# A change to a kernel

A Trainium2 kernel in Tile. Each change is traced through the code before it is run; then its result is given, and at the end why.

## The inputs

From the reference program:

~~~python
D_MODEL = 1024
BATCH = 1
SEQ = 2048
DEPTH = 1
CONV_WIDTH = 256
CONV_GROUPS = 4
DW_CONV_LEN = 31
GDN_HEADS = 4
GDN_HEAD_DIM = 64
GDN_WIDTH = GDN_HEADS * GDN_HEAD_DIM
GDN_SHORT_CONV = 4
GDN_CHUNK = 64
DIFF_HEADS = 4
DIFF_QK_DIM = 64
DIFF_V_DIM = 2 * DIFF_QK_DIM
DIFF_WIDTH = DIFF_HEADS * DIFF_V_DIM
MIX_WIDTH = CONV_WIDTH + GDN_WIDTH + DIFF_WIDTH
ATTN_BLOCK = 128
D_FF = -(-(8 * D_MODEL) // (3 * 256)) * 256
RMS_EPS = 1e-6
LN_EPS = 1e-5
IN_CONV = 2 * CONV_WIDTH
IN_GDN_QKV = 3 * GDN_WIDTH
IN_GDN_Z = GDN_WIDTH
IN_GDN_AB = 2 * GDN_HEADS
IN_DIFF_QK = DIFF_HEADS * 2 * DIFF_QK_DIM
IN_DIFF_V = DIFF_WIDTH
SPLIT_1 = IN_CONV
SPLIT_2 = SPLIT_1 + IN_GDN_QKV
SPLIT_3 = SPLIT_2 + IN_GDN_Z
SPLIT_4 = SPLIT_3 + IN_GDN_AB
SPLIT_5 = SPLIT_4 + IN_DIFF_QK
SPLIT_6 = SPLIT_5 + IN_DIFF_QK
IN_WIDTH = SPLIT_6 + IN_DIFF_V
kernel_name = 'hymba_style_conv_gdn_diffattn_block'
_first_inputs = setup_inputs
_narrow_inputs = setup_inputs
~~~

The reference program's inputs, by name, type and shape:

~~~text
x: float32 [1, 2048, 1024]
norm1_g: float32 [1, 1024]
w_in: float32 [1, 1024, 3080]
conv_dw_w: float32 [1, 31, 256]
conv_dw_b: float32 [1, 256]
conv_ln_g: float32 [1, 256]
conv_ln_b: float32 [1, 256]
gdn_conv_w: float32 [1, 4, 768]
gdn_a_log: float32 [1, 4]
gdn_dt_bias: float32 [1, 4]
gdn_norm_w: float32 [1, 64]
diff_lambda: float32 [1, 4, 64]
diff_subln_w: float32 [1, 128]
w_out: float32 [1, 1024, 1024]
norm2_g: float32 [1, 1024]
w_ffn_in: float32 [1, 1024, 5632]
w_ffn_out: float32 [1, 2816, 1024]
final_norm_g: float32 [1024]
~~~

## The kernel

This version passes the check below. Parts that the changes do not touch are left out, as marked.

~~~python
from contextlib import ExitStack
import numpy as np
import concourse.bass as bass
import concourse.tile as tile
from concourse import mybir
from concourse.masks import make_identity
from concourse._compat import with_exitstack
F32 = mybir.dt.float32
F32R = mybir.dt.float32r
AF = mybir.ActivationFunctionType
ALU = mybir.AluOpType
AX = mybir.AxisListType
PSUM = bass.MemoryType.PSUM
DRAM = bass.MemoryType.DRAM
P = 128
S = 2048
D = 1024
KD = D // P
U = 512
NU = S // U
TU = U // P
IN_W = 3080
H = 4
C = 64
DFF = 2816
NF = DFF // P
WS = 1024
SLOPES = [2.0 ** (-2 * (i + 1)) for i in range(H)]
NEG = -1e30
COL_CONV = 0
COL_QKV = 512
COL_Z = 1280
COL_DQ = 1544
COL_DK = 2056
COL_DV = 2568
def bcast(ap, n):
    return ap.unsqueeze(len(ap.shape)).to_broadcast(list(ap.shape) + [n])
@with_exitstack
def body(ctx: ExitStack, tc: tile.TileContext, x, norm1_g, w_in, conv_dw_w, conv_dw_b,
# ... lines 40 to 42 left out
    V, G, A, T = nc.vector, nc.gpsimd, nc.scalar, nc.tensor
    dbg = dbg or {}
    xf = x.rearrange("b s d -> (b s) d")
    of = out.rearrange("b s d -> (b s) d")
    dram = ctx.enter_context(tc.tile_pool(name="dram", bufs=1, space=DRAM))
    yT = dram.tile([D, S], F32, name="yT", tag="yT")
    qs = dram.tile([2, H, P, S], F32, name="qs", tag="qs")
    ks = dram.tile([2, H, P, S], F32, name="ks", tag="ks")
    vs = dram.tile([2, S, 512], F32, name="vs", tag="vs")
    gL = [dram.tile([H, U, C], F32, name=f"gL{u}", tag=f"gL{u}") for u in range(NU)]
    gT = [dram.tile([2, 2, H, 8, 32, 32], F32, name=f"gT{u}", tag=f"gT{u}") for u in range(NU)]
    const = ctx.enter_context(tc.tile_pool(name="const", bufs=1))
    ident = const.tile([P, P], F32, name="ident", tag="ident")
    make_identity(nc, ident)
    def cst(shape, name):
        return const.tile(shape, F32, name=name, tag=name)
# ... lines 59 to 61 left out
    def rsqrt_v(pool, name, x, n):
        y = pool.tile([P, n], F32, name=f"{name}y", tag=f"rsy{n}", bufs=1)
        t = pool.tile([P, n], F32, name=f"{name}t", tag=f"rst{n}", bufs=1)
        yi, ti = y.bitcast(mybir.dt.int32), t.bitcast(mybir.dt.int32)
        V.tensor_scalar(ti, x.bitcast(mybir.dt.int32), 1, None, op0=ALU.logical_shift_right)
        V.tensor_scalar(yi, ti, -1.0, magic, op0=ALU.mult, op1=ALU.add)
        for _ in range(3):
            V.scalar_tensor_tensor(t, y, -0.5, y, op0=ALU.mult, op1=ALU.mult)
            V.tensor_tensor(t, t, x, op=ALU.mult)
            V.scalar_tensor_tensor(y, t, 1.5, y, op0=ALU.add, op1=ALU.mult)
        return y
    def rsqrt(out_, in_, n):
        G.tensor_tensor(out_, in_, nhalf[:, :n], op=ALU.pow)
    wpool = ctx.enter_context(tc.tile_pool(name="wpool", bufs=1))
    wcount = [0]
    def hp(n=4000):
        return tc.high_priority(offset=n)
    def load_w(src, a, b, leng=None):
        i = wcount[0]
        wcount[0] += 1
        raw = wpool.tile([P, WS], F32, name=f"wr{i}", tag="wraw", bufs=2)
        wh = wpool.tile([P, WS], F32R, name=f"wh{i}", tag="wh", bufs=3)
        wl = wpool.tile([P, WS], F32R, name=f"wl{i}", tag="wl", bufs=3)
# ... lines 85 to 93 left out
    def w_in_pieces(c0, n):
        v = w_in[0].rearrange("(k p) c -> p k c", p=P)
        ks_ = ((0, 4), (4, 8)) if n <= 256 else ((0, 3), (3, 6), (6, 8))
        return [(a, load_w(v[:, a:b, c0:c0 + n], b - a, n)) for a, b in ks_]
    def w_col_piece(w, c0):
        return load_w(w[0].rearrange("(k p) c -> p k c", p=P)[:, :, c0:c0 + P], KD, P)
    def mm3(ps, lh, ll, rh, rl, start, stop):
        T.matmul(ps, lhsT=lh, rhs=rh, start=start, stop=False)
        T.matmul(ps, lhsT=lh, rhs=rl, start=False, stop=False)
        T.matmul(ps, lhsT=ll, rhs=rh, start=False, stop=stop)
    gctx = ctx.enter_context(ExitStack())
    gd = gctx.enter_context(tc.tile_pool(name="gd", bufs=1, side="right"))
    p1ctx = ExitStack()
    p1 = p1ctx.enter_context(tc.tile_pool(name="p1", bufs=1))
    ps_tp = gctx.enter_context(tc.tile_pool(name="ps_tp", bufs=2, space=PSUM, side="right"))
    ps_sc = gctx.enter_context(tc.tile_pool(name="ps_sc", bufs=1, space=PSUM, side="right"))
    ps_ga = p1ctx.enter_context(tc.tile_pool(name="ps_ga", bufs=2, space=PSUM))
    ps_mm = p1ctx.enter_context(tc.tile_pool(name="ps_mm", bufs=2, space=PSUM))
    x0 = [p1.tile([P, D], F32, name=f"x1_0_{tt}", tag="x1", bufs=2) for tt in range(2)]
    x0 += [gd.tile([P, D], F32, name=f"x1_0_{tt + 2}", tag=("kq2", "kd")[tt]) for tt in range(2)]
    with hp(20000):
        nc.sync.dma_start(x0[0], xf[0:P, :])
        g1b = p1.tile([P, D], F32, name="g1b", tag="g1b")
        nc.sync.dma_start(g1b, norm1_g.to_broadcast([P, D]))
        for tt in range(1, TU):
            nc.sync.dma_start(x0[tt], xf[tt * P:(tt + 1) * P, :])
    stg = gd.tile([40, 256], F32, name="stg", tag="pr")
# ... lines 121 to 124 left out
    stq = gd.tile([4, 768], F32, name="stq", tag="L")
# ... lines 126 to 164 left out
    def tpt(name):
        return ps_tp.tile([P, 512], F32, name=name, tag="tp")
    def norm_unit(u, pool, src_tiles, gb, hts, tpf, tag):
        for tt in range(TU):
            xt = src_tiles[tt]
            ss = pool.tile([P, 1], F32, name=f"{tag}ss{u}_{tt}", tag="nss", bufs=2)
            s2 = pool.tile([P, 2], F32, name=f"{tag}s2{u}_{tt}", tag="ns2", bufs=2)
            for g in range(2):
                jk = tpf(f"{tag}j{u}_{tt}_{g}") if u else ps_ga.tile([P, 512], F32, name=f"{tag}j{u}_{tt}_{g}", tag="ga")
# ... lines 174 to 189 left out
    def x_tile8(ps, hts, piece):
        wh, wl = piece
        for k in range(KD):
            g, kk = k // 4, k % 4
            mm3(ps, wh[:, k, :], wl[:, k, :], hts[g][:, 0, kk, :], hts[g][:, 1, kk, :], k == 0, k == KD - 1)
    def y_tile(ps, hts, pieces, tt):
        ts_ = slice(tt * P, (tt + 1) * P)
        for k0, (wh, wl) in pieces:
            for i in range(wh.shape[1]):
                k = k0 + i
                g, kk = k // 4, k % 4
                mm3(ps, hts[g][:, 0, kk, ts_], hts[g][:, 1, kk, ts_], wh[:, i, :], wl[:, i, :], k == 0, k == KD - 1)
    def gdn_conv(u, ps, ft, qtok):
        ut = gd.tile([P, 3 + U], F32, name=f"ut{u}_{ft}", tag="ut", bufs=2)
# ... lines 204 to 207 left out
        c = gd.tile([P, U], F32, name=f"cc{u}_{ft}", tag="cc")
# ... lines 209 to 211 left out
        th = gd.tile([P, U], F32, name=f"th{u}_{ft}", tag="th")
# ... lines 213 to 215 left out
        for tt in range(TU):
            T.transpose(tp[:, tt * P:(tt + 1) * P], th[:, tt * P:(tt + 1) * P], ident)
        A.copy(qtok[:, :, ft * P:(ft + 1) * P], tp.rearrange("p (t c) -> p t c", t=TU))
    def gdn_scalars(u, abt, ss):
        def sm(name, n=16):
            return gd.tile([P, n], F32, name=f"{name}{u}", tag=name)
        def v3(t):
            return t.rearrange("p (t h) -> p t h", h=H)
# ... lines 224 to 239 left out
        V.tensor_tensor(v3(g), v3(p), nea.unsqueeze(1).to_broadcast([P, TU, H]), op=ALU.mult)
# ... lines 241 to 269 left out
        return dict(g=v3(g), be=v3(be), G=v3(Gc), c1=c1, c2=c2, c3=c3,
                    EGL=EGL.rearrange("p (t h c) -> p t h c", h=H, c=2))
    def gdn_unit(u, qtok, abt, zs):
        ss = gd.tile([P, TU, 8], F32, name=f"gss{u}", tag="gss")
        for tt in range(TU):
            jk = gd.tile([P, 512], F32, name=f"gjk{u}_{tt}", tag="th")
# ... lines 276 to 278 left out
        KQ2 = gd.tile([P, TU, 4, P], F32, name=f"kq2_{u}", tag="kq2")
        kdv = gd.tile([P, TU, 8, C], F32, name=f"kd{u}", tag="kd")
        LQ = gd.tile([P, 2, H, TU, C], F32, name=f"L{u}", tag="L")
        L = LQ[:, 0]
        QKT = LQ[:, 1]
        for tt in range(TU):
            qk = qtok[:, tt, 0:512].rearrange("p (h d) -> p h d", d=C)
            pr = gd.tile([P, 8, C], F32, name=f"pr{u}_{tt}", tag="pr")
            pg_ = gd.tile([P, 8, C], F32, name=f"prg{u}_{tt}", tag="prg")
# ... lines 288 to 291 left out
            kq1 = gd.tile([P, 2, 2, P], F32, name=f"kq1_{u}_{tt}", tag="kq1")
# ... lines 293 to 304 left out
            tg = gd.tile([P, H, C], F32, name=f"tg{u}_{tt}", tag="tg")
            V.tensor_tensor(tg, mT.unsqueeze(1).to_broadcast([P, H, C]), bcast(sc["g"][:, tt, :], C), op=ALU.mult)
            gr = ps_ga.tile([P, 512], F32, name=f"gr{u}_{tt}", tag="ga")
            T.matmul(gr[:, 0:256], lhsT=bones, rhs=tg.rearrange("p h c -> p (h c)"), start=True, stop=True)
            dd = gd.tile([P, 2, H, C], F32, name=f"dd{u}_{tt}", tag="dd")
            bm = gd.tile([P, H, C], F32, name=f"bm{u}_{tt}", tag="tg")
# ... lines 311 to 319 left out
            for hp in range(2):
                kk = ps_ga.tile([P, 512], F32, name=f"kk{u}_{tt}_{hp}", tag="ga")
# ... lines 322 to 330 left out
        Lg = gd.tile([64, 32, 32], F32, name=f"Lg{u}", tag="Lg")
        Tt = gd.tile([64, 32, 32], F32, name=f"Tt{u}", tag="Tt")
# ... lines 333 to 337 left out
        for j in range(31):
            n = 31 - j
            tm = gd.tile([64, 256], F32, name=f"tm{u}_{j}", tag="R")
# ... lines 341 to 347 left out
        T1 = gd.tile([P, H, TU, 32], F32, name=f"T1_{u}", tag="T1")
# ... lines 349 to 356 left out
        for tt in range(TU):
            yp = ps_ga.tile([P, 512], F32, name=f"yp{u}_{tt}", tag="ga")
# ... lines 359 to 364 left out
            ys = gd.tile([P, H, 32], F32, name=f"ys{u}_{tt}", tag="tg")
            for r0 in (0, 64):
                A.copy(ys[r0:r0 + 32], yp[r0:r0 + 32, 0:128].rearrange("p (h x) -> p h x", h=H))
            wp = ps_ga.tile([P, 512], F32, name=f"wp{u}_{tt}", tag="ga")
# ... lines 369 to 375 left out
        for tt in range(TU):
            op = ps_sc.tile([P, 512], F32, name=f"op{u}_{tt}", tag="o")
            for ch in range(2):
                cs = slice(ch * C, ch * C + C)
                kp = ps_sc.tile([P, 512], F32, name=f"kp{u}_{tt}_{ch}", tag="sc")
# ... lines 381 to 383 left out
                R = gd.tile([P, H, C], F32, name=f"R{u}_{tt}_{ch}", tag="R")
                V.tensor_tensor(R[cs], kdv[cs, tt, 4:8], kp[cs, 0:256].rearrange("p (h e) -> p h e", h=H), op=ALU.subtract)
                vp = ps_sc.tile([P, 512], F32, name=f"vp{u}_{tt}_{ch}", tag="sc")
# ... lines 387 to 389 left out
                vn = gd.tile([P, 256], F32, name=f"vn{u}_{tt}_{ch}", tag="vn")
# ... lines 391 to 397 left out
                dp = ps_sc.tile([P, 512], F32, name=f"dp{u}_{tt}_{ch}", tag="sc")
# ... lines 399 to 406 left out
            os_ = gd.tile([P, H, C], F32, name=f"os{u}_{tt}", tag="os")
# ... lines 408 to 410 left out
            so = gd.tile([P, H], F32, name=f"so{u}_{tt}", tag="so")
# ... lines 412 to 416 left out
            if u < NU - 1:
                tp = ps_ga.tile([P, 512], F32, name=f"ot{u}_{tt}", tag="ga")
# ... lines 419 to 423 left out
            yg = gd.tile([P, 2, P], F32, name=f"yg{u}_{tt}", tag="yg", bufs=2)
# ... lines 425 to 427 left out
    def conv_mixer(u, hc):
        acc = []
        acc2 = gd.tile([P, 2, U], F32, name=f"ca{u}", tag="Tt")
        for ct in range(2):
            a = acc2[:, ct, :]
            b = gd.tile([P, U], F32, name=f"cb{u}_{ct}", tag=("pr", "prg")[ct])
            A.activation(b, hc[:, ct, 0:U], AF.Identity, bias=cwT[:, ct, 31:32], scale=cwT[:, ct, 0:1])
            for j in range(1, 10):
                m = gd.tile([P, U], F32, name=f"cm{u}_{ct}_{j}", tag=("kq1", "dd")[j % 2])
                A.activation(m, hc[:, ct, j:j + U], AF.Copy, scale=cwT[:, ct, j:j + 1])
                G.tensor_tensor(b, b, m, op=ALU.add)
            V.tensor_scalar(a, hc[:, ct, 10:10 + U], cwT[:, ct, 10:10 + 1], None, op0=ALU.mult)
            for j in range(10 + 1, 31):
                V.scalar_tensor_tensor(a, hc[:, ct, j:j + U], cwT[:, ct, j:j + 1], a, op0=ALU.mult, op1=ALU.add)
            V.tensor_tensor(a, a, b, op=ALU.add)
            acc.append(a)
        xn = gd.tile([P, TU, 256], F32, name=f"cxn{u}", tag="Lg")
        for tt in range(TU):
            tp = ps_sc.tile([P, 512], F32, name=f"ctp{u}_{tt}", tag="o")
            for ct in range(2):
                T.transpose(tp[:, ct * P:(ct + 1) * P], acc[ct][:, tt * P:(tt + 1) * P], ident)
            st = gd.tile([P, 6], F32, name=f"cst{u}_{tt}", tag="cst", bufs=2)
            V.bn_stats(st, tp[:, 0:256])
            mv = gd.tile([P, 2], F32, name=f"cmv{u}_{tt}", tag="cmv", bufs=2)
            V.bn_aggr(mv, st)
            rs_ = gd.tile([P, 1], F32, name=f"crs{u}_{tt}", tag="crs", bufs=2)
            V.tensor_scalar_add(rs_, mv[:, 1:2], 1e-5)
            rsqrt(rs_, rs_, 1)
            V.tensor_scalar(xn[:, tt, :], tp[:, 0:256], mv[:, 0:1], rs_, op0=ALU.subtract, op1=ALU.mult)
        for ct in range(2):
            tp = ps_sc.tile([P, 512], F32, name=f"ctq{u}_{ct}", tag="o")
            for tt in range(TU):
                T.transpose(tp[:, tt * P:(tt + 1) * P], xn[:, tt, ct * P:(ct + 1) * P], ident)
            yl = acc[ct]
            A.activation(yl, tp, AF.Identity, bias=cwT[:, ct, 33:34], scale=cwT[:, ct, 32:33])
# ... lines 463 to 466 left out
    def ln1(u):
        xts = list(x0) if u == 0 else []
        for tt in range(TU if u else 0):
            xt = p1.tile([P, D], F32, name=f"x1_{u}_{tt}", tag="x1", bufs=2)
            nc.scalar.dma_start(xt, xf[u * U + tt * P:u * U + (tt + 1) * P, :])
            xts.append(xt)
        hts = [p1.tile([P, 2, 4, U], F32R, name=f"ht{u}_{g}", tag="ht", bufs=4) for g in range(2)]
        norm_unit(u, p1, xts, g1b, hts, tpt, "n")
        return hts
    nhts = ln1(0)
    for ct in range(2):
# ... lines 478 to 486 left out
    for u in range(NU):
        tok = slice(u * U, (u + 1) * U)
        hts = nhts
        def mmt(name):
            return ps_mm.tile([P, 512], F32, name=name, tag="mm")
        qtok = gd.tile([P, TU, 768], F32, name=f"qtok{u}", tag="qtok")
        for ft in range(6):
            ps = mmt(f"mq{u}_{ft}")
            x_tile8(ps, hts, w_col_piece(w_in, COL_QKV + ft * P))
            with hp(8000):
                gdn_conv(u, ps, ft, qtok)
        pc = w_in_pieces(COL_Z, 264)
        zs = gd.tile([P, TU, 256], F32, name=f"zs{u}", tag="zs", bufs=2)
        abt = gd.tile([P, TU, 8], F32, name=f"abt{u}", tag="abt")
        for tt in range(TU):
            ps = mmt(f"mz{u}_{tt}")
            y_tile(ps[:, 0:264], hts, pc, tt)
            with hp():
                V.tensor_copy(abt[:, tt, :], ps[:, 256:264])
                A.activation(zs[:, tt, :], ps[:, 0:256], AF.Tanh, scale=0.5)
                V.scalar_tensor_tensor(zs[:, tt, :], zs[:, tt, :], 1.0, ps[:, 0:256], op0=ALU.add, op1=ALU.mult)
        if u + 1 < NU:
            nhts = ln1(u + 1)
        gdn_unit(u, qtok, abt, zs)
        def conv_in():
            hc = gd.tile([P, 2, 30 + U], F32, name=f"hc{u}", tag="hc")
            G.tensor_copy(hc[:, :, 0:30], hist30)
            for ct in range(2):
                pg = mmt(f"mg{u}_{ct}")
                x_tile8(pg, hts, w_col_piece(w_in, COL_CONV + 256 + ct * P))
                tg_ = hc[:, ct, 30:30 + U]
                with hp():
                    A.activation(tg_, pg, AF.Tanh, scale=0.5)
                pv = mmt(f"mv{u}_{ct}")
                x_tile8(pv, hts, w_col_piece(w_in, COL_CONV + ct * P))
                with hp():
                    V.scalar_tensor_tensor(hc[:, ct, 30:30 + U], tg_, 1.0, pv, op0=ALU.add, op1=ALU.mult)
            G.tensor_copy(hist30, hc[:, :, U:U + 30])
            return hc
        for (col, dst, scl) in ((COL_DQ, qs, 0.125), (COL_DK, ks, 1.0)):
            for h in range(H):
                if True:
                    ps = mmt(f"ma{u}_{col}_{h}")
                    x_tile8(ps, hts, w_col_piece(w_in, col + h * P))
                    s_ = scl / SLOPES[h] if scl != 1.0 else 1.0
                    qh = p1.tile([P, U], F32R, name=f"qh{u}_{col}_{h}", tag="qe", bufs=4)
                    ql = p1.tile([P, U], F32R, name=f"ql{u}_{col}_{h}", tag="qe", bufs=4)
                    with hp():
                        if s_ == 1.0:
                            A.copy(qh, ps)
                            V.tensor_tensor(ql, ps, qh.bitcast(F32), op=ALU.subtract)
                        else:
                            A.mul(qh, ps, s_)
                            V.scalar_tensor_tensor(ql, ps, s_, qh.bitcast(F32), op0=ALU.mult, op1=ALU.subtract)
                    nc.scalar.dma_start(dst[0, h, :, tok], qh.bitcast(F32))
                    nc.scalar.dma_start(dst[1, h, :, tok], ql.bitcast(F32))
        for gi_ in range(2):
            pc = w_in_pieces(COL_DV + 256 * gi_, 256)
            for tt in range(TU):
                ps = mmt(f"mw{u}_{gi_}_{tt}")
                y_tile(ps[:, 0:256], hts, pc, tt)
                qe = p1.tile([P, 2, 256], F32R, name=f"ve{u}_{gi_}_{tt}", tag="qe", bufs=4)
                with hp():
                    A.copy(qe[:, 0], ps[:, 0:256])
                    V.tensor_tensor(qe[:, 1], ps[:, 0:256], qe[:, 0].bitcast(F32), op=ALU.subtract)
                t0 = u * U + tt * P
                nc.scalar.dma_start(vs[:, t0:t0 + P, gi_ * 256:(gi_ + 1) * 256].rearrange("l p c -> p l c"), qe.bitcast(F32))
        conv_mixer(u, conv_in())
    p1ctx.close()
    if dbg.get("stop") == 1:
        nc.scalar.dma_start(dbg["yT"][0:512], yT[0:512])
        nc.scalar.dma_start(dbg["qs"], qs)
        nc.scalar.dma_start(dbg["ks"], ks)
        nc.scalar.dma_start(dbg["vs"], vs)
        return
    class Rot:
        def __init__(self, shape, dt, *slots):
            self.shape, self.dt, self.slots, self.i = shape, dt, list(slots), 0
        def add(self, *slots):
            self.slots += slots
        def __call__(self, name):
            pool, tag = self.slots[self.i % len(self.slots)]
            self.i += 1
            return pool.tile(self.shape, self.dt, name=name, tag=tag, bufs=1)
    def slots(pool, tag, n):
        return [(pool, f"{tag}{i}") for i in range(n)]
    def bank(*b):
        return Rot([P, 512], F32, *b)
    p2ctx = ExitStack()
    at = p2ctx.enter_context(tc.tile_pool(name="at", bufs=1, reuse_waits="tile"))
    psl = ctx.enter_context(tc.tile_pool(name="psl", bufs=1, space=PSUM, reuse_waits="tile"))
    bl = slots(psl, "bl", 4)
    sct, ptt, pot = bank(bl[0], bl[1]), bank(bl[2]), bank(bl[3])
    def at1(shape, name):
        return at.tile(shape, F32, name=name, tag=name)
    dm = at1([P, S], "dm")
    G.iota(dm, pattern=[[1, S]], base=-(S - P), channel_multiplier=-1, allow_small_or_imprecise_dtypes=True)
    G.affine_select(dm, dm, pattern=[[-1, S]], compare_op=ALU.is_ge, fill=NEG, base=S - P, channel_multiplier=1)
    sw = at1([P, 1], "sw")
    nc.sync.dma_start(sw, diff_subln_w.rearrange("o e -> e o"), allow_slow_non_contiguous=True)
    V.tensor_scalar_mul(sw, sw, 0.8 * P ** 0.5)
    epsn = at1([P, 2], "epsn")
    V.memset(epsn, 1e-6 * P)
    lv = at.tile([P, 4, C], F32, name="lv", tag="ob", bufs=2)
    nc.sync.dma_start(lv.rearrange("p a b -> p (a b)"),
                      diff_lambda.rearrange("o a b -> o (a b)").to_broadcast([P, 4 * C]))
    lp = at.tile([P, 2, C], F32, name="lp", tag="on", bufs=2)
    V.tensor_tensor(lp, lv[:, 0::2, :], lv[:, 1::2, :], op=ALU.mult)
# ... lines 595 to 599 left out
    HALF = 1024
    def attn_scores(h, i, c, qq, kt_, ls):
        W = (i + 1) * P
        q0 = (i % 2) * P
        groups = []
        for h0 in range(0, W, HALF):
            w = min(HALF, W - h0)
            cuts = list(range(0, w, 512)) + [w]
            if len(cuts) > 2 and w % 512 == P:
                cuts[-2] -= P
            groups += [(h0 + a_, b_ - a_) for a_, b_ in zip(cuts, cuts[1:])]
        es = [at.tile([P, HALF], F32, name=f"e{h}_{i}_{c}_{x}", tag=f"e{c}", bufs=E0B if c == 0 else E1B)
              for x in range((W + HALF - 1) // HALF)]
        ng = len(groups)
        mx = at.tile([P, 6], F32, name=f"mx{h}_{i}_{c}", tag="mx", bufs=6)
        for gi_, (g0, w) in enumerate(groups):
            sp = sct(f"s{h}_{i}_{c}_{gi_}")
            x, k0 = g0 // HALF, g0 % HALF
            for l in range(2):
                T.matmul(sp[:, 0:w], lhsT=qq[c][:, l, q0:q0 + P], rhs=kt_[x][c][:, k0:k0 + w], start=l == 0, stop=l == 1)
            yield 2 * w / 2400, 0.2
            d0 = (15 - i) * P + g0
            V.tensor_tensor_reduce(out=es[x][:, k0:k0 + w], in0=sp[:, 0:w], in1=dm[:, d0:d0 + w],
                                   scale=1.0, scalar=-3.0e38 if gi_ == 0 else mx[:, gi_ - 1:gi_],
                                   op0=ALU.add, op1=ALU.max, accum_out=mx[:, gi_:gi_ + 1])
        V.tensor_scalar_mul(mx[:, 4:5], mx[:, ng - 1:ng], -SLOPES[h])
        if len(es) == 1:
            A.activation(es[0][:, 0:W], es[0][:, 0:W], AF.Exp, bias=mx[:, 4:5], scale=SLOPES[h], accum_out=ls)
        else:
            A.activation(es[0], es[0], AF.Exp, bias=mx[:, 4:5], scale=SLOPES[h], accum_out=ls)
            A.activation(es[1][:, 0:W - HALF], es[1][:, 0:W - HALF], AF.Exp, bias=mx[:, 4:5], scale=SLOPES[h],
                         accum_out=mx[:, 5:6])
            G.tensor_tensor(ls, ls, mx[:, 5:6], op=ALU.add)
        return es
    def attn_pair(h, j, qq, kt_, vt):
        ptile = []
        ls = at.tile([P, 2, 2], F32, name=f"ls{h}_{j}", tag="ls", bufs=4)
        for b_, i in enumerate((2 * j, 2 * j + 1)):
            W = (i + 1) * P
            es = []
            for c in range(2):
                es.append((yield from attn_scores(h, i, c, qq, kt_, ls[:, b_, c:c + 1])))
                yield 0, 0
            rl = at.tile([P, 1], F32, name=f"rl{h}_{i}", tag="rl", bufs=4)
            V.reciprocal(rl, ls[:, b_, 1:2])
            V.scalar_tensor_tensor(rl, ls[:, b_, 0:1], nlam, rl, op0=ALU.mult, op1=ALU.mult)
            for x, e0 in enumerate(es[0]):
                w = min(HALF, W - x * HALF)
                e1 = es[1][x]
                V.scalar_tensor_tensor(e0[:, 0:w], e1[:, 0:w], rl, e0[:, 0:w], op0=ALU.mult, op1=ALU.add)
            ptile.append(es[0])
        yield 0, 5
        po = pot(f"po{h}_{j}")
        for g in range(j + 1):
            pt = ptt(f"pt{h}_{j}_{g}")
            last = g == j
            n = 384 if last else 512
            for a in range(2):
                kt = 2 * g + a
                for b in range(2):
                    if last and a == 1 and b == 0:
                        continue
                    col = a * 256 + (0 if last and a == 1 else b * P)
                    T.transpose(pt[:, col:col + P], ptile[b][kt // 8][:, (kt % 8) * P:(kt % 8 + 1) * P], ident)
            yield n / 128 * 0.107, 0.2
            pp = at.tile([P, 2, 512], F32R, name=f"pp{h}_{j}_{g}", tag="pp", bufs=PPB)
            A.copy(pp[:, 0, 0:n], pt[:, 0:n])
            V.tensor_tensor(pp[:, 1, 0:n], pt[:, 0:n], pp[:, 0, 0:n].bitcast(F32), op=ALU.subtract)
            yield 0, 0.8
            for a in range(2):
                kt = 2 * g + a
                if last and a == 1:
                    o_, pc = po[:, P:2 * P], slice(256, 384)
                else:
                    o_, pc = po[:, 0:256], slice(a * 256, a * 256 + 256)
                vh, vl = vt[kt // 4][:, 0, kt % 4, :], vt[kt // 4][:, 1, kt % 4, :]
                T.matmul(o_, lhsT=vh, rhs=pp[:, 0, pc], start=kt == 0, stop=False, skip_group_check=True)
                T.matmul(o_, lhsT=vh, rhs=pp[:, 1, pc], start=False, stop=False, skip_group_check=True)
                T.matmul(o_, lhsT=vl, rhs=pp[:, 0, pc], start=False, stop=last and a == 1,
                         skip_group_check=True)
            yield n / 128 * 0.16, 0
        ob = at.tile([P, 256], F32, name=f"ob{h}_{j}", tag="ob", bufs=2)
        V.tensor_copy(ob, po[:, 0:256])
        return h, j, ls, ob
    def attn_finish(h, j, ls, ob):
        to = ptt(f"to{h}_{j}")
        for b in range(2):
            T.transpose(to[:, b * P:(b + 1) * P], ob[:, b * P:(b + 1) * P], ident)
        yield 0.22, 2
        so = at.tile([P, 2], F32, name=f"aso{h}_{j}", tag="aso", bufs=2)
        l2 = at.tile([P, 2], F32, name=f"al2{h}_{j}", tag="al2", bufs=2)
        on = at.tile([P, 2, P], F32, name=f"on{h}_{j}", tag="on", bufs=2)
        for b in range(2):
            A.activation(on[:, b, :], to[:, b * P:(b + 1) * P], AF.Square, accum_out=so[:, b:b + 1])
        G.tensor_tensor(l2, ls[:, :, 0], ls[:, :, 0], op=ALU.mult)
        G.tensor_tensor(l2, l2, epsn[:, 0:2], op=ALU.mult)
        G.tensor_tensor(so, so, l2, op=ALU.add)
        rsqrt(so, so, 2)
        for b in range(2):
            V.tensor_scalar(on[:, b, :], to[:, b * P:(b + 1) * P], so[:, b:b + 1], None, op0=ALU.mult)
        t2 = ptt(f"t2{h}_{j}")
        for b in range(2):
            T.transpose(t2[:, b * P:(b + 1) * P], on[:, b, :], ident)
        yield 0.22, 0
        ya = at.tile([P, 256], F32, name=f"ya{h}_{j}", tag="ob", bufs=2)
        V.tensor_scalar(ya, t2[:, 0:256], sw, None, op0=ALU.mult)
        nc.sync.dma_start(yT[512 + h * P:512 + (h + 1) * P, j * 256:(j + 1) * 256], ya)
    kv = {}
    def load_kv(h, u):
        tok = slice(u * U, (u + 1) * U)
        kt_, vt = kv.setdefault(h, ([], []))
        if u % 2 == 0:
            kt_.append([at.tile([P, HALF], F32R, name=f"kk{h}_{u}_{c}_{len(kv)}", tag="kk", bufs=KKB) for c in range(2)])
        for c in range(2):
            for l in range(2):
                nc.sync.dma_start(kt_[-1][c][l * C:l * C + C, (u % 2) * U:(u % 2 + 1) * U].bitcast(F32),
                                  ks[l, h, c * C:c * C + C, tok])
        v = at.tile([P, 2, 4, P], F32R, name=f"vv{h}_{u}", tag="vv", bufs=VVB)
        for l in range(2):
            nc.sync.dma_start(v[:, l].bitcast(F32), vs[l, tok, h * P:(h + 1) * P].rearrange("(t p) c -> p t c", p=P))
        vt.append(v)
    def load_q(h, j):
        qq = []
        for c in range(2):
            q = at.tile([P, 2, 256], F32R, name=f"qq{h}_{j}_{c}", tag="qq", bufs=QQB)
            for r in range(2):
                nc.sync.dma_start(q[r * C:r * C + C].bitcast(F32),
                                  qs[:, h, c * C:c * C + C, j * 256:(j + 1) * 256].rearrange("l p t -> p l t"))
            qq.append(q)
        return qq
    KKB, VVB, QQB, PPB, E0B, E1B = 4, 4, 4, 2, 4, 2
    def attn_unit(h, u):
        for j in (2 * u, 2 * u + 1):
            f = yield from attn_pair(h, j, load_q(h, j), *kv[h])
            yield from attn_finish(*f)
    def attn_first():
        for h in range(H):
            load_kv(h, 0)
            yield from attn_unit(h, 0)
            kv.pop(h)
    def attn_rest():
        for h in range(H):
            load_kv(h, 0)
            yield 0, 6
            for u in range(1, NU):
                load_kv(h, u)
                yield from attn_unit(h, u)
            kv.pop(h)
    for _ in attn_first():
        pass
    gctx.close()
    p3ctx = ctx.enter_context(ExitStack())
    pa = p3ctx.enter_context(tc.tile_pool(name="pa", bufs=1, side="right", reuse_waits="tile"))
    psr = p3ctx.enter_context(tc.tile_pool(name="psr", bufs=1, space=PSUM, side="right", reuse_waits="tile"))
    br = slots(psr, "br", 4)
    gut, dnt = bank(br[0], br[1]), bank(br[2])
    ptt.add(br[3])
    g2b = pa.tile([P, D], F32, name="g2b", tag="g2b")
    nc.sync.dma_start(g2b, norm2_g.to_broadcast([P, D]))
    ytt = Rot([P, 2, 4, U], F32R, *slots(pa, "h3", 2))
    h3t = Rot([P, 2, 4, U], F32R, *slots(pa, "h3", 2))
    x2t = Rot([P, D], F32, *slots(pa, "x2", 4))
    xnt = Rot([P, D], F32, *slots(pa, "xn", 1))
    yrt = Rot([P, U], F32, *slots(pa, "yr", 2))
    ftt = Rot([P, U], F32, *slots(pa, "ft", 2))
    act = Rot([P, 2, U], F32R, *slots(pa, "ac", 4))
    def norm2(u, x2, hts, t3t):
        for tt in range(TU):
            xt = x2[tt]
            xn = xnt(f"x3n{u}_{tt}")
            ss = pa.tile([P, 1], F32, name=f"x3s{u}_{tt}", tag="nss", bufs=2)
            A.activation(xn, xt, AF.Square, accum_out=ss)
            V.tensor_scalar(ss, ss, 1.0 / D, 1e-6, op0=ALU.mult, op1=ALU.add)
            rsqrt(ss, ss, 1)
            V.scalar_tensor_tensor(xn, xt, ss, g2b, op0=ALU.mult, op1=ALU.mult)
            for g in range(2):
                yield 0.43
                tp = t3t(f"x3t{u}_{tt}_{g}")
                for k in range(4):
                    T.transpose(tp[:, k * P:(k + 1) * P], xn[:, (4 * g + k) * P:(4 * g + k + 1) * P], ident)
                tv = tp.rearrange("p (k t) -> p k t", k=4)
                hv = hts[g][:, 0, :, tt * P:(tt + 1) * P]
                lv_ = hts[g][:, 1, :, tt * P:(tt + 1) * P]
                A.copy(hv, tv)
                V.tensor_tensor(lv_, tv, hv.bitcast(F32), op=ALU.subtract)
    def load_unit(u):
        yts = []
        for g in range(2):
            yt = ytt(f"yt{u}_{g}")
            for k in range(4):
                yr = yrt(f"yr{u}_{g}_{k}")
                nc.sync.dma_start(yr, yT[(g * 4 + k) * P:(g * 4 + k + 1) * P, u * U:(u + 1) * U])
                A.copy(yt[:, 0, k, :], yr)
                G.tensor_tensor(yt[:, 1, k, :], yr, yt[:, 0, k, :].bitcast(F32), op=ALU.subtract)
            yts.append(yt)
        x2 = []
        for tt in range(TU):
            xt = x2t(f"x2_{u}_{tt}")
            nc.sync.dma_start(xt, xf[u * U + tt * P:u * U + (tt + 1) * P, :])
            x2.append(xt)
        return yts, x2
    def out_proj(u, yts, x2, na):
        for hf in range(2):
            for t0 in range(0, TU, na):
                pss = [gut(f"po3_{u}_{hf}_{tt}") for tt in range(t0, t0 + na)]
                for e2 in range(4):
                    wh, wl = load_w(w_out[0, e2 * 256:(e2 + 1) * 256, hf * 512:(hf + 1) * 512].rearrange(
                        "(k p) c -> p k c", p=P), 2, 512)
                    for tt in range(t0, t0 + na):
                        for k in range(2):
                            kk = (e2 % 2) * 2 + k
                            ts_ = slice(tt * P, (tt + 1) * P)
                            yield 0.65
                            mm3(pss[tt - t0], yts[e2 // 2][:, 0, kk, ts_], yts[e2 // 2][:, 1, kk, ts_], wh[:, k, :],
                                wl[:, k, :], e2 == 0 and k == 0, e2 == 3 and k == 1)
                for tt in range(t0, t0 + na):
                    xs_ = x2[tt][:, hf * 512:(hf + 1) * 512]
                    V.tensor_tensor(xs_, xs_, pss[tt - t0], op=ALU.add)
    def x_tile8g(ps, hts, piece):
        wh, wl = piece
        for k in range(KD):
            yield 0.65
            g, kk = k // 4, k % 4
            mm3(ps, wh[:, k, :], wl[:, k, :], hts[g][:, 0, kk, :], hts[g][:, 1, kk, :], k == 0, k == KD - 1)
    def up(u, hts, f0, nf):
        acts = []
        for f in range(f0, f0 + nf):
            pg = gut(f"pg{u}_{f}")
            yield from x_tile8g(pg, hts, w_col_piece(w_ffn_in, f * P))
            pu = gut(f"pu{u}_{f}")
            yield from x_tile8g(pu, hts, w_col_piece(w_ffn_in, DFF + f * P))
            t_ = ftt(f"ft{u}_{f}")
            A.activation(t_, pg, AF.Tanh, scale=0.5)
            V.scalar_tensor_tensor(t_, t_, 1.0, pg, op0=ALU.add, op1=ALU.mult)
            V.scalar_tensor_tensor(t_, t_, 0.5, pu, op0=ALU.mult, op1=ALU.mult)
            ac = act(f"ac{u}_{f}")
            A.copy(ac[:, 0], t_)
            V.tensor_tensor(ac[:, 1], t_, ac[:, 0].bitcast(F32), op=ALU.subtract)
            acts.append(ac)
        return acts
    def w_down(f0, nf, hf):
        return [load_w(w_ffn_out[0, r0 * P:r0 * P + 256, hf * 512:(hf + 1) * 512].rearrange("(k p) c -> p k c", p=P), 2, 512)
                for r0 in range(f0, f0 + nf, 2)]
    def down(u, x2, acts, f0, nf, pcs, hf, tt):
        pd = dnt(f"pd{u}_{f0}_{hf}_{tt}")
        ts_ = slice(tt * P, (tt + 1) * P)
        for f in range(nf):
            yield 0.65
            wh, wl = pcs[f // 2]
            mm3(pd, acts[f][:, 0, ts_], acts[f][:, 1, ts_], wh[:, f % 2, :], wl[:, f % 2, :], f == 0, f == nf - 1)
        xs_ = x2[tt][:, hf * 512:(hf + 1) * 512]
        V.tensor_tensor(xs_, xs_, pd, op=ALU.add)
    def final(u, xt, tt):
        xo = xnt(f"xo{u}_{tt}")
        ss = pa.tile([P, 1], F32, name=f"xos{u}_{tt}", tag="nss", bufs=2)
        A.activation(xo, xt, AF.Square, accum_out=ss)
        V.tensor_scalar(ss, ss, 1.0 / D, 1e-6, op0=ALU.mult, op1=ALU.add)
        rsqrt(ss, ss, 1)
        V.scalar_tensor_tensor(xo, xt, ss, fgb, op0=ALU.mult, op1=ALU.mult)
        nc.sync.dma_start(of[u * U + tt * P:u * U + (tt + 1) * P, :], xo)
    def start_unit(u, na, t3t):
        yts, x2 = load_unit(u)
        yield from out_proj(u, yts, x2, na)
        hts = [h3t(f"h3_{u}_{g}") for g in range(2)]
        yield from norm2(u, x2, hts, t3t)
        return x2, hts
    def down_all(u, x2, acts, f0, nf):
        for hf in range(2):
            pcs = w_down(f0, nf, hf)
            for tt in range(TU):
                yield from down(u, x2, acts, f0, nf, pcs, hf, tt)
    def ffn0(box):
        x2, hts = yield from start_unit(0, 2, dnt)
        f0 = 0
        for nf in [2, 4, 4, 4, 4]:
            acts = yield from up(0, hts, f0, nf)
            yield from down_all(0, x2, acts, f0, nf)
            f0 += nf
        acts = yield from up(0, hts, f0, 4)
        box.append((x2, hts, acts))
    def merge(lead, fill, ratio):
        want = done = 0.0
        live = True
        for cost, pause in lead:
            want += cost * ratio + pause
            while live and done < want:
                x = next(fill, None)
                if x is None:
                    live = False
                else:
                    done += x
        for _ in fill:
            pass
    box = []
    with ExitStack():
        merge(attn_rest(), ffn0(box), 0)
    p2ctx.close()
    x2, hts, acts = box[0]
    pb = p3ctx.enter_context(tc.tile_pool(name="pb", bufs=1, reuse_waits="tile"))
    gut.add(bl[2], bl[3])
    dnt.add(br[3])
    ytt = Rot([P, 2, 4, U], F32R, *slots(pb, "yt", 2))
    x2t.add(*slots(pb, "x2", 4))
    xnt.add(*slots(pb, "xn", 2))
    yrt.add(*slots(pb, "yr", 2))
    act.add(*slots(pb, "ac", 4))
    t3t = bank(bl[0], bl[1])
    fgb = pb.tile([P, D], F32, name="fgb", tag="fgb")
    nc.sync.dma_start(fgb, final_norm_g.rearrange("(o d) -> o d", o=1).to_broadcast([P, D]))
    def run(gen):
        while True:
            try:
                next(gen)
            except StopIteration as e:
                return e.value
    f0, nf = NF - 4, 4
    for u in range(NU):
        last = u == NU - 1
        if u:
            f0 = 0
            sizes = [4, 4, 4, 4, 4, 2] if last else [2, 4, 4, 4, 4, 4]
            for gi_, nf in enumerate(sizes):
                acts = run(up(u, hts, f0, nf))
                if gi_ < len(sizes) - 1:
                    run(down_all(u, x2, acts, f0, nf))
                    f0 += nf
        if last:
            pcs = [w_down(f0, nf, hf) for hf in range(2)]
            for tt in range(TU):
                for hf in range(2):
                    run(down(u, x2, acts, f0, nf, pcs[hf], hf, tt))
                final(u, x2[tt], tt)
        else:
            nxt = run(start_unit(u + 1, TU, t3t))
            run(down_all(u, x2, acts, f0, nf))
            for tt in range(TU):
                final(u, x2[tt], tt)
            x2, hts = nxt
_INS = ['x', 'norm1_g', 'w_in', 'conv_dw_w', 'conv_dw_b', 'conv_ln_g', 'conv_ln_b', 'gdn_conv_w', 'gdn_a_log',
        'gdn_dt_bias', 'gdn_norm_w', 'diff_lambda', 'diff_subln_w', 'w_out', 'norm2_g', 'w_ffn_in', 'w_ffn_out',
        'final_norm_g']
def kernel(**inputs):
    import concourse.bacc as bacc
    from concourse.bass_utils import run_bass_kernel_spmd
    nc = bacc.Bacc("TRN2", target_bir_lowering=False, num_devices=1)
    arrays, args = {}, []
    for name in _INS:
        a = np.ascontiguousarray(inputs[name])
        arrays[f"in_{name}_dram"] = a
        args.append(nc.dram_tensor(f"in_{name}_dram", a.shape, mybir.dt.from_np(a.dtype), kind="ExternalInput").ap())
    args.append(nc.dram_tensor("out_0_dram", (1, S, D), F32, kind="ExternalOutput").ap())
    with tile.TileContext(nc, schedule_with_timeline_sim=True) as tc:
        body(tc, *args)
    r = run_bass_kernel_spmd(nc, [arrays], core_ids=[0])
    return r.results[0]["out_0_dram"]
~~~

## The check

Each version is built for the chip and then run in the instruction-level simulator with its race detector on. The run must end, and the outputs must be finite and agree with the reference within bounds. A version can fail by a data race, a semaphore race, a deadlock, NaN or inf, wrong values, a read of memory that it has not written, or a refusal by the build. The simulator fills memory that was never written with NaN and refuses most reads of bytes that still belong to an earlier tile. Tile gives a tile its slot at its first write; tiles of one tag take their slots in the order in which the code first writes them, while other ready work may be reordered; a deadlock over slots is found when the kernel is built.

## Change 1, to the kernel above

~~~diff
--- before.py
+++ after.py
@@ -564,10 +564,11 @@
             self.shape, self.dt, self.slots, self.i = shape, dt, list(slots), 0
         def add(self, *slots):
             self.slots += slots
-        def __call__(self, name):
+        def __call__(self, name, shape=None):
             pool, tag = self.slots[self.i % len(self.slots)]
             self.i += 1
-            return pool.tile(self.shape, self.dt, name=name, tag=tag, bufs=1)
+            return pool.tile(self.shape if shape is None else shape, self.dt if shape is None else F32, name=name,
+                             tag=tag, bufs=1)
     def slots(pool, tag, n):
         return [(pool, f"{tag}{i}") for i in range(n)]
     def bank(*b):
@@ -704,20 +705,22 @@
         ya = at.tile([P, 256], F32, name=f"ya{h}_{j}", tag="ob", bufs=2)
         V.tensor_scalar(ya, t2[:, 0:256], sw, None, op0=ALU.mult)
         nc.sync.dma_start(yT[512 + h * P:512 + (h + 1) * P, j * 256:(j + 1) * 256], ya)
-    kv = {}
     def load_kv(h, u):
-        tok = slice(u * U, (u + 1) * U)
-        kt_, vt = kv.setdefault(h, ([], []))
-        if u % 2 == 0:
-            kt_.append([at.tile([P, HALF], F32R, name=f"kk{h}_{u}_{c}_{len(kv)}", tag="kk", bufs=KKB) for c in range(2)])
-        for c in range(2):
+        kts, vts = [], []
+        for x0_ in range(0, (u + 1) * U, HALF):
+            w = min(HALF, (u + 1) * U - x0_)
+            kt_ = [at.tile([P, HALF], F32R, name=f"kk{h}_{u}_{x0_}_{c}", tag="kk", bufs=KKB) for c in range(2)]
+            for c in range(2):
+                for l in range(2):
+                    nc.sync.dma_start(kt_[c][l * C:l * C + C, 0:w].bitcast(F32), ks[l, h, c * C:c * C + C, x0_:x0_ + w])
+            kts.append(kt_)
+        for v_ in range(u + 1):
+            v = at.tile([P, 2, 4, P], F32R, name=f"vv{h}_{u}_{v_}", tag="vv", bufs=VVB)
             for l in range(2):
-                nc.sync.dma_start(kt_[-1][c][l * C:l * C + C, (u % 2) * U:(u % 2 + 1) * U].bitcast(F32),
-                                  ks[l, h, c * C:c * C + C, tok])
-        v = at.tile([P, 2, 4, P], F32R, name=f"vv{h}_{u}", tag="vv", bufs=VVB)
-        for l in range(2):
-            nc.sync.dma_start(v[:, l].bitcast(F32), vs[l, tok, h * P:(h + 1) * P].rearrange("(t p) c -> p t c", p=P))
-        vt.append(v)
+                nc.sync.dma_start(v[:, l].bitcast(F32),
+                                  vs[l, v_ * U:(v_ + 1) * U, h * P:(h + 1) * P].rearrange("(t p) c -> p t c", p=P))
+            vts.append(v)
+        return kts, vts
     def load_q(h, j):
         qq = []
         for c in range(2):
@@ -728,25 +731,19 @@
             qq.append(q)
         return qq
     KKB, VVB, QQB, PPB, E0B, E1B = 4, 4, 4, 2, 4, 2
-    def attn_unit(h, u):
-        for j in (2 * u, 2 * u + 1):
-            f = yield from attn_pair(h, j, load_q(h, j), *kv[h])
-            yield from attn_finish(*f)
-    def attn_first():
+    def attn_unit(u):
         for h in range(H):
-            load_kv(h, 0)
-            yield from attn_unit(h, 0)
-            kv.pop(h)
-    def attn_rest():
-        for h in range(H):
-            load_kv(h, 0)
-            yield 0, 6
-            for u in range(1, NU):
-                load_kv(h, u)
-                yield from attn_unit(h, u)
-            kv.pop(h)
-    for _ in attn_first():
-        pass
+            kts, vts = load_kv(h, u)
+            for j in (2 * u, 2 * u + 1):
+                f = yield from attn_pair(h, j, load_q(h, j), kts, vts)
+                yield from attn_finish(*f)
+    def run(gen):
+        while True:
+            try:
+                next(gen)
+            except StopIteration as e:
+                return e.value
+    run(attn_unit(0))
     gctx.close()
     p3ctx = ctx.enter_context(ExitStack())
     pa = p3ctx.enter_context(tc.tile_pool(name="pa", bufs=1, side="right", reuse_waits="tile"))
@@ -754,16 +751,19 @@
     br = slots(psr, "br", 4)
     gut, dnt = bank(br[0], br[1]), bank(br[2])
     ptt.add(br[3])
-    g2b = pa.tile([P, D], F32, name="g2b", tag="g2b")
-    nc.sync.dma_start(g2b, norm2_g.to_broadcast([P, D]))
     ytt = Rot([P, 2, 4, U], F32R, *slots(pa, "h3", 2))
     h3t = Rot([P, 2, 4, U], F32R, *slots(pa, "h3", 2))
     x2t = Rot([P, D], F32, *slots(pa, "x2", 4))
-    xnt = Rot([P, D], F32, *slots(pa, "xn", 1))
+    xnt = Rot([P, D], F32, *slots(pa, "xn", 2))
     yrt = Rot([P, U], F32, *slots(pa, "yr", 2))
     ftt = Rot([P, U], F32, *slots(pa, "ft", 2))
     act = Rot([P, 2, U], F32R, *slots(pa, "ac", 4))
+    def gain(name, g):
+        t = act(name, [P, D])
+        nc.sync.dma_start(t, g.to_broadcast([P, D]))
+        return t
     def norm2(u, x2, hts, t3t):
+        g2b = gain(f"g2b{u}", norm2_g)
         for tt in range(TU):
             xt = x2[tt]
             xn = xnt(f"x3n{u}_{tt}")
@@ -849,7 +849,7 @@
             mm3(pd, acts[f][:, 0, ts_], acts[f][:, 1, ts_], wh[:, f % 2, :], wl[:, f % 2, :], f == 0, f == nf - 1)
         xs_ = x2[tt][:, hf * 512:(hf + 1) * 512]
         V.tensor_tensor(xs_, xs_, pd, op=ALU.add)
-    def final(u, xt, tt):
+    def final(u, xt, tt, fgb):
         xo = xnt(f"xo{u}_{tt}")
         ss = pa.tile([P, 1], F32, name=f"xos{u}_{tt}", tag="nss", bufs=2)
         A.activation(xo, xt, AF.Square, accum_out=ss)
@@ -868,73 +868,48 @@
             pcs = w_down(f0, nf, hf)
             for tt in range(TU):
                 yield from down(u, x2, acts, f0, nf, pcs, hf, tt)
-    def ffn0(box):
-        x2, hts = yield from start_unit(0, 2, dnt)
-        f0 = 0
-        for nf in [2, 4, 4, 4, 4]:
-            acts = yield from up(0, hts, f0, nf)
-            yield from down_all(0, x2, acts, f0, nf)
-            f0 += nf
-        acts = yield from up(0, hts, f0, 4)
-        box.append((x2, hts, acts))
-    def merge(lead, fill, ratio):
-        want = done = 0.0
-        live = True
-        for cost, pause in lead:
-            want += cost * ratio + pause
-            while live and done < want:
-                x = next(fill, None)
-                if x is None:
-                    live = False
-                else:
-                    done += x
-        for _ in fill:
-            pass
-    box = []
-    with ExitStack():
-        merge(attn_rest(), ffn0(box), 0)
-    p2ctx.close()
-    x2, hts, acts = box[0]
-    pb = p3ctx.enter_context(tc.tile_pool(name="pb", bufs=1, reuse_waits="tile"))
-    gut.add(bl[2], bl[3])
-    dnt.add(br[3])
-    ytt = Rot([P, 2, 4, U], F32R, *slots(pb, "yt", 2))
-    x2t.add(*slots(pb, "x2", 4))
-    xnt.add(*slots(pb, "xn", 2))
-    yrt.add(*slots(pb, "yr", 2))
-    act.add(*slots(pb, "ac", 4))
-    t3t = bank(bl[0], bl[1])
-    fgb = pb.tile([P, D], F32, name="fgb", tag="fgb")
-    nc.sync.dma_start(fgb, final_norm_g.rearrange("(o d) -> o d", o=1).to_broadcast([P, D]))
-    def run(gen):
-        while True:
-            try:
-                next(gen)
-            except StopIteration as e:
-                return e.value
-    f0, nf = NF - 4, 4
+    def fin_gain(u):
+        return gain(f"fgb{u}", final_norm_g.rearrange("(o d) -> o d", o=1))
+    for u in range(1, NU):
+        run(attn_unit(u))
+    fgb = None
+    x2, hts = run(start_unit(0, 2, dnt))
     for u in range(NU):
         last = u == NU - 1
-        if u:
-            f0 = 0
-            sizes = [4, 4, 4, 4, 4, 2] if last else [2, 4, 4, 4, 4, 4]
-            for gi_, nf in enumerate(sizes):
-                acts = run(up(u, hts, f0, nf))
-                if gi_ < len(sizes) - 1:
-                    run(down_all(u, x2, acts, f0, nf))
-                    f0 += nf
+        f0 = 0
+        sizes = [4, 4, 4, 4, 4, 2] if last else [2, 4, 4, 4, 4, 4]
+        for gi_, nf in enumerate(sizes):
+            if (u, gi_) == (1,5):
+                p2ctx.close()
+                pb = p3ctx.enter_context(tc.tile_pool(name="pb", bufs=1, reuse_waits="tile"))
+                gut.add(bl[2], bl[3])
+                dnt.add(br[3])
+                ytt = Rot([P, 2, 4, U], F32R, *slots(pb, "yt", 2))
+                x2t.add(*slots(pb, "x2", 4))
+                xnt.add(*slots(pb, "xn", 2))
+                yrt.add(*slots(pb, "yr", 2))
+                act.add(*slots(pb, "ac", 4))
+                t3t = bank(bl[0], bl[1])
+                fgb = pb.tile([P, D], F32, name="fgb", tag="fgb")
+                nc.sync.dma_start(fgb, final_norm_g.rearrange("(o d) -> o d", o=1).to_broadcast([P, D]))
+            acts = run(up(u, hts, f0, nf))
+            if gi_ < len(sizes) - 1:
+                run(down_all(u, x2, acts, f0, nf))
+                f0 += nf
         if last:
             pcs = [w_down(f0, nf, hf) for hf in range(2)]
             for tt in range(TU):
                 for hf in range(2):
                     run(down(u, x2, acts, f0, nf, pcs[hf], hf, tt))
-                final(u, x2[tt], tt)
+                final(u, x2[tt], tt, fgb)
         else:
-            nxt = run(start_unit(u + 1, TU, t3t))
+            if fgb is not None:
+                nxt = run(start_unit(u + 1, TU, t3t))
             run(down_all(u, x2, acts, f0, nf))
+            fg = fin_gain(u) if fgb is None else fgb
             for tt in range(TU):
-                final(u, x2[tt], tt)
-            x2, hts = nxt
+                final(u, x2[tt], tt, fg)
+            x2, hts = nxt if fgb is not None else run(start_unit(u + 1, 2, dnt))
 _INS = ['x', 'norm1_g', 'w_in', 'conv_dw_w', 'conv_dw_b', 'conv_ln_g', 'conv_ln_b', 'gdn_conv_w', 'gdn_a_log',
         'gdn_dt_bias', 'gdn_norm_w', 'diff_lambda', 'diff_subln_w', 'w_out', 'norm2_g', 'w_ffn_in', 'w_ffn_out',
         'final_norm_g']
~~~

### Trace

**Step 1. Hunks in diff order.**
- `Rot.__call__` takes an optional shape; with it the tile is F32 instead of `self.dt`, in the next rotation slot.
- `load_kv(h, u)` returns fresh lists and loads all keys and values for units 0..u (tags `kk`, `vv`, 4 bufs each).
- `attn_unit(u)` loops heads inside; `run` moves up; `run(attn_unit(0))` replaces `attn_first`.
- The `g2b` tile is removed from `pa`; `xnt` starts with 2 slots; `gain` puts a [128, 1024] F32 tile in an `act` slot.
- `norm2` makes its own `g2b{u}`; `final` takes `fgb`.
- `ffn0`, `merge` and `attn_rest` go. Attention units 1..3 run first, then FFN units from 0. The `p2ctx.close()` and pool `pb`, with all `add` calls, move to `(u, gi_) == (1,5)`.
- Unit tail: `start_unit(u+1)` comes before the last `down_all` if `fgb` is set, after `final` otherwise.

**Step 2. The gain tile's shape and bytes.** An `act` tile is [P, 2, 512] F32R, 4096 bytes per partition; a gain is [P, 1024] F32, also 4096. `final_norm_g.rearrange("(o d) -> o d", o=1)` is [1, 1024], and `g.to_broadcast([P, D])` gives [128, 1024], written by the sync DMA before the `scalar_tensor_tensor` reads. In `pa`, `g2b` removes 4096 bytes and the second `xn` slot adds 4096, so the sum stays.

**Step 3. Keys and values.** For u=0: `range(0, 512, 1024)` gives x0_=0, w=512; two `kk` tiles, one `vv`. Scores read columns below W=(i+1)*128, and i ≤ 3 gives 512, which is written. For u=2: x0_=0 with w=1024 and x0_=1024 with w=512; i ≤ 11 gives W=1536, so 512 columns of half 1. For u=3: four `kk` tiles, four `vv` tiles, exactly 4 buffers each. Both j of a head finish before the next head's loads in code order, so those loads wait only on earlier readers. `vt[kt // 4]` reaches at most index 3. Rows l*C cover both halves of 128 partitions. This closes by counts.

**Step 4. yT.** Rows 512.. are written by `attn_finish` for every u before `start_unit(0, 2, dnt)` in code order, and `yT` is a tile whose accesses are tracked. All reads in `load_unit` follow their writers.

**Step 5. `act` rotation.** Unit 0: g2b0 takes i=0, 22 acts take i=1..22, `fgb0` takes i=23. Groups of four live acts use all four slots, but `down_all` of that group comes before the next allocation. Unit 1: g2b1 is i=24, the first five groups (2+4+4+4+4=18) take 25..42. At i=43 the ring has 8 slots: 43%8=3, so slots 3,4,5,6; the old occupants i=39..42 were consumed by `down_all`. g2b2 takes 47%8=7, away from the four live acts. No collision here.

**Step 6. `h3` and `yt` slots.** Unit 1's `yt` tiles take `h30`, `h31` after unit 0's last `up`; `h3_1` takes them after `out_proj(1)`. From unit 2 `ytt` is the new `pb` ring, seen by `load_unit` as a variable of the enclosing body. `h3_2_0` waits for `h3_1_0`, last read in `up` of unit 1's final group, which precedes `start_unit(2)`. Closed.

**Step 7. `x2t` rotation: does a unit prefetched before the previous one ends get other slots?** In the earlier code `x2t.add` came after only `load_unit(0)`, with i=4; 4%8=4 gave the `pb` slots to unit 1. Now `load_unit(0)` takes i=0..3, slots x20..x23 of `pa`. `load_unit(1)`, run at the end of unit 0 with four slots, takes i=4..7, and i%4 gives x20..x23 of `pa` again, safely since `final(0, ...)` came first. At (1,5) `x2t.add(*slots(pb, "x2", 4))` makes eight slots with i=8. In unit 1's tail `fgb is not None`, so `nxt = run(start_unit(u + 1, TU, t3t))` runs first: `x2_2_0` gets 8%8=0, which is (`pa`, "x20"), then 1, 2, 3. These are the slots of `x2_1_0`..`x2_1_3`, each with `bufs=1`.

**Step 8. Are unit 1's x2 tiles still in use there?** After `start_unit(2)` comes `run(down_all(u, x2, acts, f0, nf))`, whose `V.tensor_tensor(xs_, xs_, pd, op=ALU.add)` reads and writes them, and `final(u, x2[tt], tt, fg)` reads them. So the release of `x2_1_0` depends on `final(1, ., 0)`, while the first write of `x2_2_0`, the sync DMA of `load_unit(2)`, needs that release.

**Step 9. Can reordering let `down_all(1)` and `final(1)` go first?** `down_all(1)` needs weights from `load_w`, tags `wh`/`wl` with 3 buffers, first written in code order, behind all of `out_proj(2)`. `out_proj(2)` has `na=4`: for hf=0 it fills the four `gut` banks, released by `V.tensor_tensor(xs_, xs_, pss[tt - t0], op=ALU.add)`, which needs `x2_2_*`. For hf=1 the four `gut` tiles need those banks again, so its matmuls cannot run. Its four weight pieces need four `wh` buffers out of three; the fourth waits for the first's matmuls. The weights of `w_down(1)` stand behind the fourth. The body of `load_w` is partly left out, but tags and counts are printed.

A second loop closes too: `final(1)` needs `xo1_*` in the `xn` slots after `x3n2_*`, which read `x2_2_*`.

The cycle is: `x2_2_0` write → release of `x2_1_0` → `down_all(1)`/`final(1)` → weights → `out_proj(2)` hf=1 → `gut` release → add on `x2_2_0`. Reordering does not break it, since same-tag first writes keep code order.

**Step 10. Remaining places.** `xnt` has 2+2 slots. `gut.add(bl[2], bl[3])` comes after attention has ended, and its old banks are consumed by then. `t3t` is read only once `fgb` is set, and assigned together with it. `dnt.add(br[3])` shares a bank with `ptt`, whose uses are over. Tile names stay distinct (`g2b0`.., `fgb0`, `fgb`).

**Step 11. Weighing.** The one fault is the phase of the `x2t` ring: i=8 at the `add` instead of 4, so unit 2's residual tiles land on unit 1's live tiles. Tile waits for the release rather than overwriting, so no stale data or race arises; the slot wait cycle holds on every schedule and should be met at build. The forecast is a deadlock.

Verdict before the run: it deadlocks (chance of passing: 3 in 100).

### Result

The version deadlocked.

~~~text
DeadlockException: Deadlock detected!
Tile yr3_1_2_22797 (needed by I-22798, InstDMACopy from kernel.py::791) is waiting for a slot of tag 'yr0' of pool 'pb' (bufs=1); all of that tag's slots are held by yr3_0_2_22780.
Tile yr3_1_3_22801 (needed by I-22802, InstDMACopy from kernel.py::791) is waiting for a slot of tag 'yr1' of pool 'pb' (bufs=1); all of that tag's slots are held by yr3_0_3_22784.
Tile yt3_0_22771 (needed by I-22782, InstTensorCopy from kernel.py::792) is waiting for a slot of tag 'yt0' of pool 'pb' (bufs=1); all of that tag's slots are held by yt2_0_19939.
Tile yr3_1_0_22789 (needed by I-22790, InstDMACopy from kernel.py::791) is waiting for a slot of tag 'yr0' of pool 'pa' (bufs=1); all of that tag's slots are held by yr3_0_0_22772.
Tile x2_2_0_19973 (needed by I-19974, InstDMACopy from kernel.py::798) is waiting for a slot of tag 'x20' of pool 'pa' (bufs=1); all of that tag's slots are held by x2_1_0_17243.
Tile yr3_1_1_22793 (needed by I-22794, InstDMACopy from kernel.py::791) is waiting for a slot of tag 'yr1' of pool 'pa' (bufs=1); all of that tag's slots are held by yr3_0_1_22776.
Tile x2_2_1_19975 (needed by I-19976, InstDMACopy from kernel.py::798) is waiting for a slot of tag 'x21' of pool 'pa' (bufs=1); all of that tag's slots are held by x2_1_1_17245.
Tile x2_2_2_19977 (needed by I-19978, InstDMACopy from kernel.py::798) is waiting for a slot of tag 'x22' of pool 'pa' (bufs=1); all of that tag's slots are held by x2_1_2_17247.
Tile x2_2_3_19979 (needed by I-19980, InstDMACopy from kernel.py::798) is waiting for a slot of tag 'x23' of pool 'pa' (bufs=1); all of that tag's slots are held by x2_1_3_17249.
Tile po3_2_1_0_20117 (needed by I-20129, InstMatmult from kernel.py::101) is waiting for a slot of tag 'br0' of pool 'psr' (bufs=1); all of that tag's slots are held by po3_2_0_0_19981.
[cut]
~~~

## Trying a fix

Steps 7 to 9 already found it: the message's `x2_2_0` waits for `x20` of pool `pa`, held by `x2_1_0`, and `po3_2_1_0` waits behind `po3_2_0_0`. The list is cut. Unit 2 needs the `pb` slots first, so the ring's order must change.

~~~diff
--- before.py
+++ after.py
@@ -886,5 +886,5 @@
                 dnt.add(br[3])
                 ytt = Rot([P, 2, 4, U], F32R, *slots(pb, "yt", 2))
-                x2t.add(*slots(pb, "x2", 4))
+                x2t.slots[:0] = slots(pb, "x2", 4)
                 xnt.add(*slots(pb, "xn", 2))
                 yrt.add(*slots(pb, "yr", 2))
~~~

At i=8 the ring of eight now begins with `pb`, so `x2_2_*` are free of `x2_1_*`; at i=12 unit 3 takes the `pa` slots, freed by `final(1)`. No bytes are added. The `act`, `xn`, `yr` and `gut` counts show no second overlap. The remaining risk is a fault behind the cut message or at the late opening of `pb`; the counts make a pass likely. Chance of passing: 88 in 100.

The patched version passed the check.

The run confirms that the phase of the `x2t` ring was the whole fault for the check; the patched version was not run on a chip. The patch cures the fault and gives up nothing: the prefetch of unit 2 stays. The cause's "the ring's order must change" says too much: an `x2t.i` of 4 beside the `add` gives units 2 and 3 the same slots.

## Why change 1 failed

Tiles of one tag are first written in code order, which is the check's rule, so with `bufs=1` a prefetched tile needs a slot whose last holder can finish without it; here `final(1)`, which still reads `x2_1_*`, stands behind work on `x2_2_*`. In the passing kernel the `add` came after `load_unit(0)` only, with `i` at 4, so neighbouring units alternated between `pa` and `pb`.

On a chip. The build stops while the instructions are being ordered, so no program exists and nothing reaches a chip.

The trace in hindsight. The trace's forecast was right. Step 7 decided it with 8 % 8 = 0, and steps 8 and 9 closed the cycle. The message confirms the four `x2` pairs and the `gut` wait: recounted, `gut` has 96 calls before unit 1's last `up` and 104 after, so `po3_2_0_0` lands on `br0`.

Step 1 is false in "with all `add` calls, move": six move, but `ptt.add(br[3])` stays before the attention of units 1..3. Nothing later rests on it. In step 5 only slot 3 of the four had an old occupant, i=39; slots 4, 5 and 6 are new ones of `pb`, so its conclusion stands.

The first loop of step 9 rests partly on `load_w`, whose body is partly left out. The printed part of the message shows no wait on `wh`, `wl` or `xn`, and the pass of the patched version does not settle those links either, since the new slots remove the first wait of both loops. The printed code does settle the `xn` link, and the second loop needs no `load_w`: in `xnt`, `x3n2_0` takes 12 % 4 = 0 and `xo1_0` takes 16 % 4 = 0, the same slot, so `final(1)` waits for `x3n2_0`, which reads `x2_2_0`.

To carry over. When slots are appended to a rotating ring at a new point in the program, compute the ring's index modulo the new length there, and check whether the next tiles land on slots whose holders are used again after the prefetch. If they do, those later uses must be able to run without anything that needs the prefetched tiles, through data or through the order of another tag's slots; otherwise the build deadlocks.
